# Where the deferred per-head work is flushed inside the two mixer output projections

A Trainium2 kernel in Tile, reviewed for correctness before it was run.

## The reference

~~~python
import math
import jax, jax.numpy as jnp
from jax import lax
import numpy as np
D_MODEL = 2048
BATCH = 1
SEQ = 256
DEPTH = 2
DEC_BATCH = 8
DEC_SEQ = 4
PAST_LEN = 1024
PAGE_SIZE = 128
N_A_LAYERS = DEPTH // 2
N_B_LAYERS = DEPTH - N_A_LAYERS
HGRN_EXPAND = 128
HGRN_HEADS = D_MODEL // HGRN_EXPAND
HGRN_DK = HGRN_EXPAND
HGRN_DV = D_MODEL // HGRN_HEADS
HGRN_WIDTH = HGRN_HEADS * HGRN_DK
HGRN_CHUNK = 16
ATTN_HEAD_DIM = 64
ATTN_Q_HEADS = D_MODEL // ATTN_HEAD_DIM
ATTN_KV_HEADS = max(1, ATTN_Q_HEADS // 8)
ATTN_GROUP = ATTN_Q_HEADS // ATTN_KV_HEADS
WINDOW = 128
ROT_DIM = ATTN_HEAD_DIM // 4
ROPE_THETA = 500000.0
D_FF = int(math.ceil(8 * D_MODEL / 3 / 256)) * 256
RMS_EPS = 1e-6
kernel_name = "yoco_hgrn2_swa_sink_decode_step"
def rmsnorm(x, g):
    xf = x.astype(jnp.float32)
    y = xf * lax.rsqrt(jnp.mean(xf * xf, axis=-1, keepdims=True) + RMS_EPS)
    return (y * g.astype(jnp.float32)).astype(x.dtype)
def swiglu(xn, w_gate_up, w_down):
    gate, up = jnp.split(xn @ w_gate_up, 2, axis=-1)
    return (jax.nn.silu(gate) * up) @ w_down
def rope(x, pos):
    inv = ROPE_THETA ** (-jnp.arange(0, ROT_DIM, 2, dtype=jnp.float32) / ROT_DIM)
    ang = pos.astype(jnp.float32)[:, None] * inv[None, :]
    cos = jnp.cos(ang)[None, :, None, :]
    sin = jnp.sin(ang)[None, :, None, :]
    xr = x[..., :ROT_DIM].astype(jnp.float32)
    x1, x2 = jnp.split(xr, 2, axis=-1)
    rot = jnp.concatenate([x1 * cos - x2 * sin, x2 * cos + x1 * sin], axis=-1)
    return jnp.concatenate([rot.astype(x.dtype), x[..., ROT_DIM:]], axis=-1)
def gla_chunked(q, k, v, log_f, S0):
    B, T, H, DK = q.shape
    DV = v.shape[-1]
    C = math.gcd(T, HGRN_CHUNK)
    n = T // C
    def to_chunks(a):
        return jnp.moveaxis(a.astype(jnp.float32).reshape(B, n, C, *a.shape[2:]), 1, 0)
    tril = jnp.tril(jnp.ones((C, C), dtype=bool))
    def step(S, inp):
        qc, kc, vc, gc = inp
        b = jnp.cumsum(gc, axis=1)
        o_inter = jnp.einsum('bthk,bhkv->bthv', qc * jnp.exp(b), S)
        diff = b[:, :, None] - b[:, None, :]
        decay = jnp.exp(jnp.where(tril[None, :, :, None, None], diff, -jnp.inf))
        scores = jnp.einsum('bthk,bshk,btshk->btsh', qc, kc, decay)
        o_intra = jnp.einsum('btsh,bshv->bthv', scores, vc)
        b_last = b[:, -1]
        S_new = jnp.exp(b_last)[..., None] * S + jnp.einsum(
            'bshk,bshv->bhkv', kc * jnp.exp(b_last[:, None] - b), vc)
        return S_new, o_inter + o_intra
    S, o = lax.scan(step, S0.astype(jnp.float32),
                    (to_chunks(q), to_chunks(k), to_chunks(v), to_chunks(log_f)))
    o = jnp.moveaxis(o, 0, 1).reshape(B, T, H, DV)
    return o.astype(q.dtype), S.astype(S0.dtype)
def hgrn2_mixer(xn, w_in, lb, g_norm, w_out, S0):
    B, T, _ = xn.shape
    q, f, i, g = jnp.split(xn @ w_in, 4, axis=-1)
    q = jax.nn.silu(q).reshape(B, T, HGRN_HEADS, HGRN_DK)
    fg = lb + (1.0 - lb) * jax.nn.sigmoid(f.astype(jnp.float32))
    log_f = jnp.log(fg).reshape(B, T, HGRN_HEADS, HGRN_DK)
    k = (1.0 - fg).astype(xn.dtype).reshape(B, T, HGRN_HEADS, HGRN_DK)
    v = i.reshape(B, T, HGRN_HEADS, HGRN_DV)
    o, S = gla_chunked(q, k, v, log_f, S0)
    o = rmsnorm(o, g_norm.reshape(HGRN_HEADS, HGRN_DV))
    o = o.reshape(B, T, HGRN_WIDTH) * jax.nn.silu(g)
    return o @ w_out, S
def shared_kv(h, kv_norm, w_kv, pos):
    B, T, _ = h.shape
    k, v = jnp.split(rmsnorm(h, kv_norm) @ w_kv, 2, axis=-1)
    k = rope(k.reshape(B, T, ATTN_KV_HEADS, ATTN_HEAD_DIM), pos)
    v = v.reshape(B, T, ATTN_KV_HEADS, ATTN_HEAD_DIM)
    return k, v
def sink_attention(q, k, v, q_pos, k_pos, sinks):
    s = jnp.einsum('bnqhgd,bnkhd->bnhgqk', q, k).astype(jnp.float32) * (ATTN_HEAD_DIM ** -0.5)
    qp = q_pos[:, :, None]
    kp = k_pos[:, None, :]
    mask = (kp >= 0) & (kp <= qp) & (qp - kp < WINDOW)
    s = jnp.where(mask[None, :, None, None], s, -jnp.inf)
    sink = sinks.astype(jnp.float32).reshape(ATTN_KV_HEADS, ATTN_GROUP)[None, None, :, :, None, None]
    m = jnp.maximum(jnp.max(s, axis=-1, keepdims=True), sink)
    p = jnp.exp(s - m)
    p = p / (jnp.sum(p, axis=-1, keepdims=True) + jnp.exp(sink - m))
    return jnp.einsum('bnhgqk,bnkhd->bnqhgd', p.astype(v.dtype), v)
def swa_prompt(xn, w_q, sinks, w_out, k, v, pos):
    B, T, _ = xn.shape
    BLK = WINDOW
    nb = T // BLK
    q = rope((xn @ w_q).reshape(B, T, ATTN_Q_HEADS, ATTN_HEAD_DIM), pos)
    q = q.reshape(B, nb, BLK, ATTN_KV_HEADS, ATTN_GROUP, ATTN_HEAD_DIM)
    pad = ((0, 0), (BLK, 0), (0, 0), (0, 0))
    k_pad, v_pad = jnp.pad(k, pad), jnp.pad(v, pad)
    def band(a):
        return jnp.concatenate([a[:, :T].reshape(B, nb, BLK, *a.shape[2:]),
                                a[:, BLK:].reshape(B, nb, BLK, *a.shape[2:])], axis=2)
    kp_pad = jnp.arange(-BLK, T, dtype=jnp.int32)
    kp = jnp.concatenate([kp_pad[:T].reshape(nb, BLK), kp_pad[BLK:].reshape(nb, BLK)], axis=1)
    o = sink_attention(q, band(k_pad), band(v_pad), pos.reshape(nb, BLK), kp, sinks)
    return o.reshape(B, T, ATTN_Q_HEADS * ATTN_HEAD_DIM) @ w_out
def swa_sample(xn, w_q, sinks, w_out, k_all, v_all, q_pos, k_pos):
    B, T, _ = xn.shape
    q = rope((xn @ w_q).reshape(B, T, ATTN_Q_HEADS, ATTN_HEAD_DIM), q_pos)
    q = q.reshape(B, 1, T, ATTN_KV_HEADS, ATTN_GROUP, ATTN_HEAD_DIM)
    o = sink_attention(q, k_all[:, None], v_all[:, None], q_pos[None], k_pos[None], sinks)
    return o.reshape(B, T, ATTN_Q_HEADS * ATTN_HEAD_DIM) @ w_out
def trunk(x, pos, S_init, past_k, past_v, past_pos,
          norm_mix_pre, norm_mix_post, norm_ffn_pre, norm_ffn_post,
          hgrn_w_in, hgrn_lower_bounds, hgrn_g_norm, hgrn_w_out,
          kv_norm, w_kv, attn_w_q, attn_sinks, attn_w_out,
          ffn_w_gate_up, ffn_w_down):
    lbs = jnp.cumsum(jax.nn.softmax(hgrn_lower_bounds.astype(jnp.float32), axis=0), axis=0)
    h = x
    new_states = []
    k_sh = v_sh = None
    for l in range(DEPTH):
        hn = rmsnorm(h, norm_mix_pre[l])
        if l < N_A_LAYERS:
            mix, S_l = hgrn2_mixer(hn, hgrn_w_in[l], lbs[l], hgrn_g_norm[l], hgrn_w_out[l], S_init[l])
            new_states.append(S_l)
        else:
            j = l - N_A_LAYERS
            if past_k is None:
                mix = swa_prompt(hn, attn_w_q[j], attn_sinks[j], attn_w_out[j], k_sh, v_sh, pos)
            else:
                mix = swa_sample(hn, attn_w_q[j], attn_sinks[j], attn_w_out[j],
                                 jnp.concatenate([past_k, k_sh], axis=1),
                                 jnp.concatenate([past_v, v_sh], axis=1),
                                 pos, jnp.concatenate([past_pos, pos]))
        h = h + rmsnorm(mix, norm_mix_post[l])
        h = h + rmsnorm(swiglu(rmsnorm(h, norm_ffn_pre[l]), ffn_w_gate_up[l], ffn_w_down[l]),
                        norm_ffn_post[l])
        if l == N_A_LAYERS - 1:
            k_sh, v_sh = shared_kv(h, kv_norm, w_kv, pos)
    return h, jnp.stack(new_states), k_sh, v_sh
def setup_inputs(seed: int = 0) -> dict:
    key = jax.random.key(seed)
    ks = jax.random.split(key, 24)
    f32 = jnp.float32
    def w(k, shape, fan_in):
        return jax.random.normal(k, shape, f32) * (fan_in ** -0.5)
    def gain(k, shape):
        return 1.0 + 0.02 * jax.random.normal(k, shape, f32)
    w_buf = min(WINDOW, PAST_LEN)
    return {
        "x_prompt": jax.random.normal(ks[0], (BATCH, SEQ, D_MODEL), f32),
        "x_sample": jax.random.normal(ks[1], (DEC_BATCH, DEC_SEQ, D_MODEL), f32),
        "state_hgrn": jax.random.normal(ks[2], (N_A_LAYERS, DEC_BATCH, HGRN_HEADS, HGRN_DK, HGRN_DV), f32),
        "cache_k_win": jax.random.normal(ks[3], (DEC_BATCH, w_buf, ATTN_KV_HEADS, ATTN_HEAD_DIM), f32),
        "cache_v_win": jax.random.normal(ks[4], (DEC_BATCH, w_buf, ATTN_KV_HEADS, ATTN_HEAD_DIM), f32),
        "norm_mix_pre": gain(ks[5], (DEPTH, D_MODEL)),
        "norm_mix_post": gain(ks[6], (DEPTH, D_MODEL)),
        "norm_ffn_pre": gain(ks[7], (DEPTH, D_MODEL)),
        "norm_ffn_post": gain(ks[8], (DEPTH, D_MODEL)),
        "hgrn_w_in": w(ks[9], (N_A_LAYERS, D_MODEL, 4 * HGRN_WIDTH), D_MODEL),
        "hgrn_lower_bounds": jax.random.normal(ks[10], (N_A_LAYERS + 1, HGRN_WIDTH), f32),
        "hgrn_g_norm": gain(ks[11], (N_A_LAYERS, HGRN_HEADS * HGRN_DV)),
        "hgrn_w_out": w(ks[12], (N_A_LAYERS, HGRN_WIDTH, D_MODEL), HGRN_WIDTH),
        "kv_norm": gain(ks[13], (D_MODEL,)),
        "w_kv": w(ks[14], (D_MODEL, 2 * ATTN_KV_HEADS * ATTN_HEAD_DIM), D_MODEL),
        "attn_w_q": w(ks[15], (N_B_LAYERS, D_MODEL, ATTN_Q_HEADS * ATTN_HEAD_DIM), D_MODEL),
        "attn_sinks": 0.5 * jax.random.normal(ks[16], (N_B_LAYERS, ATTN_Q_HEADS), f32),
        "attn_w_out": w(ks[17], (N_B_LAYERS, ATTN_Q_HEADS * ATTN_HEAD_DIM, D_MODEL), ATTN_Q_HEADS * ATTN_HEAD_DIM),
        "ffn_w_gate_up": w(ks[18], (DEPTH, D_MODEL, 2 * D_FF), D_MODEL),
        "ffn_w_down": w(ks[19], (DEPTH, D_FF, D_MODEL), D_FF),
    }
def reference(x_prompt, x_sample, state_hgrn, cache_k_win, cache_v_win,
              norm_mix_pre, norm_mix_post, norm_ffn_pre, norm_ffn_post,
              hgrn_w_in, hgrn_lower_bounds, hgrn_g_norm, hgrn_w_out,
              kv_norm, w_kv, attn_w_q, attn_sinks, attn_w_out,
              ffn_w_gate_up, ffn_w_down):
    weights = (norm_mix_pre, norm_mix_post, norm_ffn_pre, norm_ffn_post,
               hgrn_w_in, hgrn_lower_bounds, hgrn_g_norm, hgrn_w_out,
               kv_norm, w_kv, attn_w_q, attn_sinks, attn_w_out,
               ffn_w_gate_up, ffn_w_down)
    Bp, Tp, _ = x_prompt.shape
    Ts = x_sample.shape[1]
    pos_p = jnp.arange(Tp, dtype=jnp.int32)
    S0_p = jnp.zeros((N_A_LAYERS, Bp, HGRN_HEADS, HGRN_DK, HGRN_DV), x_prompt.dtype)
    y_prompt, S_p, k_p, v_p = trunk(x_prompt, pos_p, S0_p, None, None, None, *weights)
    w_buf = cache_k_win.shape[1]
    pos_s = PAST_LEN + jnp.arange(Ts, dtype=jnp.int32)
    past_pos = PAST_LEN - w_buf + jnp.arange(w_buf, dtype=jnp.int32)
    y_sample, S_s, k_s, v_s = trunk(x_sample, pos_s, state_hgrn, cache_k_win, cache_v_win, past_pos, *weights)
    w_p = min(WINDOW, Tp)
    return (y_prompt, y_sample, S_p, S_s, k_p[:, Tp - w_p:], v_p[:, Tp - w_p:], k_s, v_s)
_drawn_inputs = setup_inputs
def setup_inputs(seed=0):
    import zlib
    import numpy as np
    out = dict(_drawn_inputs(seed))
    spreads = {}
    factors = {'norm_ffn_post': 3.258,
     'hgrn_g_norm': 2.737,
     'kv_norm': 20.877,
     'attn_sinks': 14.122,
     'cache_k_win': 8.0,
     'cache_v_win': 8.0}
    for name, (base, spread) in spreads.items():
        noise = np.random.default_rng([zlib.crc32(name.encode()), seed]).standard_normal(out[name].shape)
        drawn = base * np.exp(spread * noise) if base else spread * noise
        out[name] = __import__('jax').numpy.asarray(drawn.astype(out[name].dtype))
    for name, factor in factors.items():
        out[name] = (out[name] * factor).astype(out[name].dtype)
    return out
~~~

## The kernel before

This version read memory that it had not written, or went out of bounds:

~~~text
RuntimeError: Attempt to read data for sbuf tensor xa_16713 (id: 1869) accessed memory that's potentially conflicting with
  - xa_16225 (line 94, 
~~~

~~~python
from collections import deque
from contextlib import ExitStack
import numpy as np
import concourse.bass as bass
import concourse.bacc as bacc
import concourse.tile as tile
from concourse import mybir
from concourse.bass_utils import run_bass_kernel_spmd
F32 = mybir.dt.float32
F32R = mybir.dt.float32r
U8 = mybir.dt.uint8
AF = mybir.ActivationFunctionType
ALU = mybir.AluOpType
P = 128
D = 2048
KT = D // P
TP = 256
NB = 8
TS = 32
NT = TP + TS
H = 16
DFF = 5632
NF = DFF // P
HD = 64
NPAIR = 2
WIN = 128
PAST = 1024
EPS = 1e-6
NEG = -1.0e30
ROT = 16
THETA = 500000.0
LEVELS = (1, 2, 4, 8, 16, 32, 64)
G_MIX_PRE, G_MIX_POST, G_FFN_PRE, G_FFN_POST = 0, 32, 64, 96
G_KV, G_GN, G_LB = 128, 144, 160
NG = 192
def trunk(tc, I, O):
    nc = tc.nc
    ctx = ExitStack()
    const = ctx.enter_context(tc.tile_pool(name="const", bufs=1))
    xa = ctx.enter_context(tc.tile_pool(name="xa", bufs=4))
    wr = ctx.enter_context(tc.tile_pool(name="wr", bufs=3))
    wh = ctx.enter_context(tc.tile_pool(name="wh", bufs=5))
    wl = ctx.enter_context(tc.tile_pool(name="wl", bufs=5))
    sc = ctx.enter_context(tc.tile_pool(name="sc", bufs=2))
    pp = ctx.enter_context(tc.tile_pool(name="pp", bufs=5, space=bass.MemoryType.PSUM))
    pm = ctx.enter_context(tc.tile_pool(name="pm", bufs=3, space=bass.MemoryType.PSUM))
    def mm(out, lhsT, rhs, start, stop):
        nc.tensor.matmul(out, lhsT, rhs, start=start, stop=stop, skip_group_check=True)
    def small(name="pm"):
        return pm.tile([P, 512], F32, tag="pm", name=name)
    gains = const.tile([P, NG], F32, name="gains")
    nc.sync.dma_start(gains, I["gains"])
    h = const.tile([P, KT, NT], F32, name="h")
    for q in range(4):
        nc.sync.dma_start(h[:, 4 * q:4 * q + 4, :], I["x"][:, 4 * q:4 * q + 4, :])
    ident = const.tile([P, P], F32, name="ident")
    nc.gpsimd.dma_start(ident, I["ident"])
    ones = const.tile([P, P], F32, name="ones")
    nc.vector.memset(ones, 1.0)
    epsb = const.tile([P, 1], F32, name="epsb")
    nc.vector.memset(epsb, EPS)
    bg = deque()
    def pump(n=1):
        while n > 0 and bg:
            try:
                next(bg[0])
                n -= 1
            except StopIteration:
                bg.popleft()
    def drain():
        while bg:
            pump(1)
    def project(wsrc, xs, nk, steps=1):
        accs = [pp.tile([P, 512], F32, tag="acc", name="acc") for _ in range(4)]
        for c in range(nk // 2):
            raw = wr.tile([P, 2, 512], F32, tag="raw", name="raw")
            nc.sync.dma_start(raw.rearrange("p a b -> p (a b)"), wsrc(c))
            hi = wh.tile([P, 2, 512], F32R, tag="hi", name="hi")
            nc.scalar.copy(hi, raw)
            lo = wl.tile([P, 2, 512], F32R, tag="lo", name="lo")
            nc.vector.tensor_sub(lo, raw, hi.bitcast(F32))
            for kk in range(2):
                kt = 2 * c + kk
                xh, xl = xs(kt)
                for m in range(4):
                    wh_, wl_ = hi[:, kk, m * P:(m + 1) * P], lo[:, kk, m * P:(m + 1) * P]
                    out = accs[m][:, :NT]
                    mm(out, wh_, xh, kt == 0, False)
                    mm(out, wh_, xl, False, False)
                    mm(out, wl_, xh, False, kt == nk - 1)
                pump(steps)
        return [a[:, :NT] for a in accs]
    def operand():
        return xa.tile([P, 8, 2, NT], F32R, tag="xa", name="xa")
    def mix_tile():
        return operand().bitcast(F32).rearrange("p a b n -> p (a b) n")
    def picker(tiles):
        return lambda kt: (tiles[kt // 8][:, kt % 8, 0, :], tiles[kt // 8][:, kt % 8, 1, :])
    def make_x_tile(tiles, kt, gcol):
        xh, xl = picker(tiles)(kt)
        g = gains[:, gcol + kt:gcol + kt + 1]
        nc.scalar.activation(xh, h[:, kt, :], AF.Identity, scale=g)
        nc.vector.scalar_tensor_tensor(xl, h[:, kt, :], g, xh.bitcast(F32), op0=ALU.mult, op1=ALU.subtract)
    def add_square(ss, src, first):
        if first:
            nc.scalar.activation(ss, src, AF.Square)
        else:
            sq = sc.tile([P, NT], F32, tag="sq", name="sq")
            nc.scalar.activation(sq, src, AF.Square)
            nc.vector.tensor_add(ss, ss, sq)
    def rsqrt_mean(out, y0, ms, n):
        nc.scalar.activation(y0, ms, AF.Ln, bias=epsb, scale=1.0 / n)
        nc.scalar.activation(y0, y0, AF.Exp, scale=-0.5)
        nc.vector.tensor_scalar(ms, ms, -0.5 / n, -0.5 * EPS, op0=ALU.mult, op1=ALU.add)
        nc.vector.tensor_mul(ms, ms, y0)
        nc.vector.tensor_mul(ms, ms, y0)
        nc.vector.scalar_tensor_tensor(out, ms, 1.5, y0, op0=ALU.add, op1=ALU.mult)
    def finish_norm(ss, name):
        ps = small()
        mm(ps[:, :NT], ones, ss, True, True)
        ms = sc.tile([P, NT], F32, tag="nms", name="nms", bufs=1)
        nc.vector.tensor_copy(ms, ps[:, :NT])
        y0 = sc.tile([P, NT], F32, tag="ny0", name="ny0", bufs=1)
        r = sc.tile([P, NT], F32, tag=name, name=name, bufs=1)
        rsqrt_mean(r, y0, ms, D)
        return r
    def new_ss():
        return sc.tile([P, NT], F32, tag="ss", name="ss")
    def pre_norm():
        ss = new_ss()
        for kt in range(KT):
            add_square(ss, h[:, kt, :], kt == 0)
        return finish_norm(ss, "rpre")
    def post_norm(mix, ss, gcol, then):
        r = finish_norm(ss, "rpost")
        for kt in range(KT):
            t = sc.tile([P, NT], F32, tag="pn", name="pn")
            nc.vector.scalar_tensor_tensor(t, mix[:, kt, :], gains[:, gcol + kt:gcol + kt + 1], r, op0=ALU.mult, op1=ALU.mult)
            nc.vector.tensor_add(h[:, kt, :], h[:, kt, :], t)
            then(kt)
    def ffn(l, x, r, mix):
        parts = [16, 16, 12]
        ss = new_ss()
        base = 0
        for pi, n in enumerate(parts):
            act = [operand() for _ in range((n + 7) // 8)]
            pick = picker(act)
            for g in range(n // 2):
                gi = (base + 2 * g) // 2
                accs = project(lambda c: I["w_gu"][l, gi, c], picker(x), KT)
                for a in range(2):
                    t1 = sc.tile([P, NT], F32, tag="f1", name="f1")
                    nc.vector.tensor_mul(t1, accs[2 * a], r)
                    nc.scalar.activation(t1, t1, AF.Silu)
                    t2 = sc.tile([P, NT], F32, tag="f2", name="f2")
                    nc.vector.tensor_mul(t2, accs[2 * a + 1], r)
                    nc.vector.tensor_mul(t2, t2, t1)
                    ah, al = pick(2 * g + a)
                    nc.scalar.copy(ah, t2)
                    nc.vector.tensor_sub(al, t2, ah.bitcast(F32))
            for mg in range(4):
                kc0 = base // 2
                accs = project(lambda c: I["w_dn"][l, mg, kc0 + c], pick, n)
                for m in range(4):
                    dst = mix[:, 4 * mg + m, :]
                    if pi == 0:
                        nc.scalar.copy(dst, accs[m])
                    else:
                        nc.vector.tensor_add(dst, accs[m], dst)
                    if pi == len(parts) - 1:
                        add_square(ss, dst, mg == 0 and m == 0)
            base += n
        return ss
    def out_proj(wname, o, mix, steps):
        ss = new_ss()
        for mg in range(4):
            accs = project(lambda c: I[wname][mg, c], picker(o), KT, steps=steps)
            for m in range(4):
                add_square(ss, accs[m], mg == 0 and m == 0)
                nc.scalar.copy(mix[:, 4 * mg + m, :], accs[m])
        return ss
    x = [operand(), operand()]
    for kt in range(KT):
        make_x_tile(x, kt, G_MIX_PRE)
    r = pre_norm()
    lb = const.tile([P, 4, H], F32, name="lb")
    b0, b1 = gains[:, G_LB:G_LB + H], gains[:, G_LB + H:G_LB + 2 * H]
    nc.vector.tensor_max(lb[:, 0, :], b0, b1)
    nc.vector.tensor_sub(lb[:, 1, :], b0, lb[:, 0, :])
    nc.vector.tensor_sub(lb[:, 2, :], b1, lb[:, 0, :])
    nc.scalar.activation(lb[:, 1:3, :], lb[:, 1:3, :], AF.Exp)
    nc.vector.tensor_add(lb[:, 0, :], lb[:, 1, :], lb[:, 2, :])
    nc.vector.reciprocal(lb[:, 3, :], lb[:, 0, :])
    nc.vector.tensor_mul(lb[:, 0, :], lb[:, 1, :], lb[:, 3, :])
    nc.vector.tensor_scalar(lb[:, 1, :], lb[:, 0, :], -1.0, 1.0, op0=ALU.mult, op1=ALU.add)
    with tc.tile_pool(name="hg", bufs=2) as hg:
        lmask = hg.tile([P, 7, 2, 64], U8, name="lmask", bufs=1)
        nc.gpsimd.dma_start(lmask, I["lmask"])
        imask = hg.tile([P, 2, P], U8, name="imask", bufs=1)
        nc.gpsimd.dma_start(imask, I["imask"])
        bmask = hg.tile([TS, NB], F32, name="bmask", bufs=1)
        nc.gpsimd.dma_start(bmask, I["bmask"])
        scores, scores_s = [], []
        for z in range(2):
            t = hg.tile([P, 3 * P], F32, name=f"sc{z}", bufs=1)
            nc.gpsimd.memset(t, 0.0)
            scores.append(t)
            t = hg.tile([TS, TS], F32, name=f"scs{z}", bufs=1)
            nc.gpsimd.memset(t, 0.0)
            scores_s.append(t)
        o_op = [operand(), operand()]
        o_pick = picker(o_op)
        batch = []
        def gate_norm(items):
            n = len(items)
            ssb = hg.tile([P, 2, NT], F32, tag="ssb", name="ssb", bufs=1)
            for j, (_, o_sb, _) in enumerate(items):
                sq = sc.tile([P, NT], F32, tag="sq", name="sq")
                nc.scalar.activation(sq, o_sb, AF.Square)
                ps = small()
                mm(ps[:, :NT], ones, sq, True, True)
                nc.scalar.copy(ssb[:, j, :], ps[:, :NT])
                yield
            y0 = hg.tile([P, 2, NT], F32, tag="y0", name="y0", bufs=1)
            rsqrt_mean(y0[:, :n, :], y0[:, :n, :], ssb[:, :n, :], P)
            yield
            for j, (hd, o_sb, gs) in enumerate(items):
                nc.vector.scalar_tensor_tensor(o_sb, o_sb, gains[:, G_GN + hd:G_GN + hd + 1], y0[:, j, :], op0=ALU.mult, op1=ALU.mult)
                nc.vector.tensor_mul(o_sb, o_sb, gs)
                oh, ol = o_pick(hd)
                nc.scalar.copy(oh, o_sb)
                nc.vector.tensor_sub(ol, o_sb, oh.bitcast(F32))
                yield
        def evacuate(hd, accs, r):
            fg = hg.tile([P, NT], F32, tag="fg", name="fg")
            nc.vector.tensor_mul(fg, accs[1], r)
            nc.scalar.activation(fg, fg, AF.Sigmoid)
            q = hg.tile([P, NT], F32, tag="q", name="q")
            nc.vector.tensor_mul(q, accs[0], r)
            s = sc.tile([P, NT], F32, tag="f1", name="sig")
            nc.scalar.activation(s, q, AF.Sigmoid)
            v = sc.tile([P, NT], F32, tag="f2", name="v")
            nc.vector.tensor_mul(v, accs[2], r)
            gs = hg.tile([P, NT], F32, tag="gs", name="gs", bufs=3)
            nc.vector.tensor_mul(gs, accs[3], r)
            s2 = sc.tile([P, NT], F32, tag="f1", name="sig2")
            nc.scalar.activation(s2, gs, AF.Sigmoid)
            nc.vector.tensor_scalar(fg, fg, lb[:, 1, hd:hd + 1], lb[:, 0, hd:hd + 1], op0=ALU.mult, op1=ALU.add)
            k = hg.tile([P, NT], F32, tag="k", name="k")
            nc.vector.tensor_scalar(k, fg, -1.0, 1.0, op0=ALU.mult, op1=ALU.add)
            nc.vector.tensor_mul(q, q, s)
            nc.vector.tensor_mul(gs, gs, s2)
            return q, fg, k, v, gs
        def recurrence(hd, q, fg, k, v, gs, s0):
            scp, scs = scores[hd % 2], scores_s[hd % 2]
            blk = scp.rearrange("p (a c) -> p a c", a=3)
            ps = small()
            for t in range(2):
                nc.tensor.transpose(ps[:, t * P:(t + 1) * P], v[:, t * P:(t + 1) * P], ident)
            nc.tensor.transpose(ps[:TS, 2 * P:3 * P], v[:, TP:NT], ident)
            vt = hg.tile([P, 2, P], F32, tag="vt", name="vt")
            nc.scalar.copy(vt.rearrange("p a b -> p (a b)"), ps[:, :2 * P])
            vs = hg.tile([TS, P], F32, tag="vs", name="vs")
            nc.scalar.copy(vs, ps[:TS, 2 * P:3 * P])
            vb = hg.tile([TS, NB, P], F32, tag="vb", name="vb", bufs=1)
            nc.vector.tensor_tensor(vb, vs.unsqueeze(1).broadcast_to([TS, NB, P]), bmask.unsqueeze(2).broadcast_to([TS, NB, P]), op=ALU.mult)
            yield
            ps = small()
            for t in range(2):
                mm(ps[:, t * P:(t + 1) * P], k[:, t * P:(t + 1) * P], q[:, t * P:(t + 1) * P], t == 0, True)
            mm(ps[:TS, TP:NT], k[:, TP:NT], q[:, TP:NT], False, True)
            nc.vector.copy_predicated(blk[:, 0:2, :], imask, ps[:, :TP].rearrange("p (a c) -> p a c", a=2))
            nc.vector.copy_predicated(scs, imask[:TS, 0, :TS], ps[:TS, TP:NT])
            nc.vector.tensor_mul(q, q, fg)
            yield
            T, tw = fg, NT
            tt = hg.tile([P, NT], F32, tag="tt", name="tt")
            toff = 0
            t4 = None
            for li, B in enumerate(LEVELS):
                ps = small()
                for t in range(2):
                    rhs = q[:, t * P:(t + 1) * P].rearrange("p (j two b) -> p j two b", two=2, b=B)[:, :, 1, :]
                    mm(ps[:, t * 64:(t + 1) * 64].rearrange("p (j b) -> p j b", b=B), k[:, t * P:(t + 1) * P], rhs, t == 0, True)
                if B < 4:
                    rhs = q[:, TP:NT].rearrange("p (j two b) -> p j two b", two=2, b=B)[:, :, 1, :]
                    mm(ps[:TS, 128:144].rearrange("p (j b) -> p j b", b=B), k[:, TP:NT], rhs, False, True)
                dst = scp[:, :2 * P].rearrange("p (j two b) -> p j two b", two=2, b=B)[:, :, 1, :]
                nc.vector.copy_predicated(dst, lmask[:, li].rearrange("p t c -> p (t c)").rearrange("p (j b) -> p j b", b=B),
                                          ps[:, :128].rearrange("p (j b) -> p j b", b=B))
                if B < 4:
                    dst = scs.rearrange("p (j two b) -> p j two b", two=2, b=B)[:, :, 1, :]
                    nc.vector.copy_predicated(dst, lmask[:TS, li, 0, :16].rearrange("p (j b) -> p j b", b=B),
                                              ps[:TS, 128:144].rearrange("p (j b) -> p j b", b=B))
                W = NT if B < 4 else TP
                nb = W // (2 * B)
                Tv = T[:, :2 * nb].rearrange("p (j two) -> p j two", two=2)
                kv = k[:, :W].rearrange("p (j two b) -> p j two b", two=2, b=B)
                qv = q[:, :W].rearrange("p (j two b) -> p j two b", two=2, b=B)
                nc.vector.tensor_mul(kv[:, :, 0, :], kv[:, :, 0, :], Tv[:, :, 1:2].broadcast_to([P, nb, B]))
                nc.vector.tensor_mul(qv[:, :, 1, :], qv[:, :, 1, :], Tv[:, :, 0:1].broadcast_to([P, nb, B]))
                Tn = tt[:, toff:toff + nb]
                toff += nb
                nc.vector.tensor_mul(Tn, Tv[:, :, 0], Tv[:, :, 1])
                T = Tn
                if B == 2:
                    t4 = Tn[:, 64:72]
                yield
            ps = small()
            mm(ps[:, :P], k[:, :P], q[:, P:TP], True, True)
            nc.scalar.copy(blk[:, 2, :], ps[:, :P])
            nc.vector.tensor_scalar_mul(k[:, :P], k[:, :P], T[:, 1:2])
            yield
            ps = small()
            for t in range(2):
                nc.tensor.transpose(ps[:, t * P:(t + 1) * P], k[:, t * P:(t + 1) * P], ident)
            nc.tensor.transpose(ps[:TS, 2 * P:3 * P], k[:, TP:NT], ident)
            ktk = hg.tile([P, 2, P], F32, tag="ktk", name="ktk", bufs=1)
            nc.scalar.copy(ktk.rearrange("p a b -> p (a b)"), ps[:, :2 * P])
            kts = hg.tile([TS, P], F32, tag="kts", name="kts", bufs=1)
            nc.scalar.copy(kts, ps[:TS, 2 * P:3 * P])
            yield
            ps = small()
            mm(ps[:, :TP].rearrange("p (a c) -> p a c", a=2), vt[:, 0, :], blk[:, 0::2, :], True, False)
            mm(ps[:, P:TP], vt[:, 1, :], blk[:, 1, :], False, True)
            mm(ps[:, TP:NT], vs, scs, False, False)
            for b in range(NB):
                mm(ps[:, TP + 4 * b:TP + 4 * b + 4], s0[:, b, :], q[:, TP + 4 * b:TP + 4 * b + 4], False, True)
            o_sb = hg.tile([P, NT], F32, tag="o", name="o", bufs=3)
            nc.scalar.copy(o_sb, ps[:, :NT])
            yield
            ps = small()
            mm(ps[:, :P], ktk[:, 0, :], vt[:, 0, :], True, False)
            mm(ps[:, :P], ktk[:, 1, :], vt[:, 1, :], False, True)
            sp = hg.tile([P, P], F32, tag="sp", name="sp", bufs=1)
            nc.scalar.copy(sp, ps[:, :P])
            nc.gpsimd.dma_start(O["sp"][hd], sp)
            yield
            sn = hg.tile([P, NB, P], F32, tag="sn", name="sn", bufs=1)
            for half in range(2):
                ps = small()
                mm(ps.rearrange("p (b c) -> p b c", b=4), kts, vb[:, 4 * half:4 * half + 4, :], True, True)
                for bq in range(4):
                    b = 4 * half + bq
                    nc.vector.scalar_tensor_tensor(sn[:, b, :], s0[:, b, :], t4[:, b:b + 1], ps[:, bq * P:(bq + 1) * P], op0=ALU.mult, op1=ALU.add)
                yield
            nc.gpsimd.dma_start(O["ss"][hd], sn)
            batch.append((hd, o_sb, gs))
            if len(batch) == 2:
                items = list(batch)
                batch.clear()
                yield from gate_norm(items)
        for hd in range(H):
            s0 = hg.tile([P, NB, P], F32, tag="s0", name="s0")
            nc.gpsimd.dma_start(s0, I["s0"][hd])
            accs = project(lambda c: I["w_in"][hd, c], picker(x), KT)
            drain()
            vals = evacuate(hd, accs, r)
            bg.append(recurrence(hd, *vals, s0))
        mix = mix_tile()
        ss = out_proj("w_oh", o_op, mix, 2)
        drain()
    x = [operand(), operand()]
    post_norm(mix, ss, G_MIX_POST, lambda kt: make_x_tile(x, kt, G_FFN_PRE))
    r = pre_norm()
    with tc.tile_pool(name="mixa", bufs=1) as mp:
        mix = mp.tile([P, KT, NT], F32, name="mix")
        ss = ffn(0, x, r, mix)
        xkv = [operand(), operand()]
        post_norm(mix, ss, G_FFN_POST, lambda kt: make_x_tile(xkv, kt, G_KV))
    r = pre_norm()
    with tc.tile_pool(name="at", bufs=2) as at:
        tab = at.tile([P, 2, NT], F32, name="tab", bufs=1)
        nc.gpsimd.dma_start(tab, I["rope"])
        pmask = at.tile([P, 3 * P], F32, name="pmask", bufs=1)
        nc.gpsimd.dma_start(pmask, I["pmask"])
        smask = at.tile([P, 2, 160], F32, name="smask", bufs=1)
        nc.gpsimd.dma_start(smask, I["smask"])
        sink_p = at.tile([P, NPAIR, 8, 2, 2], F32, name="sink_p", bufs=1)
        nc.gpsimd.dma_start(sink_p, I["sink_p"])
        sink_s = at.tile([P, NPAIR, 2, 2], F32, name="sink_s", bufs=1)
        nc.gpsimd.dma_start(sink_s, I["sink_s"])
        kc = at.tile([P, NPAIR, NB, WIN], F32, name="kc", bufs=1)
        nc.gpsimd.dma_start(kc, I["kc"])
        vc = at.tile([P, NB, 4 * HD], F32, name="vc", bufs=1)
        nc.gpsimd.dma_start(vc, I["vc"])
        perm = [(i + 8) % 16 if i < 16 else i for i in range(32)]
        accs = project(lambda c: I["w_kv"][c], picker(xkv), KT)
        for z in range(2):
            nc.vector.tensor_mul(tab[:, z, :], tab[:, z, :], r)
        kk = at.tile([P, NPAIR, NT], F32, name="kk", bufs=1)
        def rotate(acc, t1, t2):
            nc.vector.stream_shuffle(t2, acc, perm)
            nc.vector.tensor_mul(t1, acc, tab[:, 0, :])
            nc.vector.tensor_mul(t2, t2, tab[:, 1, :])
        vtok = at.tile([P, 2, 4 * HD], F32, name="vtok", bufs=1)
        vnew = at.tile([TS, 4 * HD], F32, name="vnew", bufs=1)
        for a in range(2):
            t1 = sc.tile([P, NT], F32, tag="f1", name="t1")
            t2 = sc.tile([P, NT], F32, tag="f2", name="t2")
            rotate(accs[a], t1, t2)
            nc.vector.tensor_add(kk[:, a, :], t1, t2)
            nc.gpsimd.dma_start(O["k"][a], kk[:, a, P:NT])
        for a in range(2):
            v = sc.tile([P, NT], F32, tag="f1", name="v")
            nc.vector.tensor_mul(v, accs[2 + a], r)
            nc.gpsimd.dma_start(O["v"][a], v[:, P:NT])
            ps = small()
            for t in range(2):
                nc.tensor.transpose(ps[:, t * P:(t + 1) * P], v[:, t * P:(t + 1) * P], ident)
            nc.tensor.transpose(ps[:TS, 2 * P:3 * P], v[:, TP:NT], ident)
            nc.scalar.copy(vtok[:, :, a * P:(a + 1) * P], ps[:, :2 * P].rearrange("p (a b) -> p a b", a=2))
            nc.scalar.copy(vnew[:, a * P:(a + 1) * P], ps[:TS, 2 * P:3 * P])
        x = [operand(), operand()]
        for kt in range(KT):
            make_x_tile(x, kt, G_MIX_PRE + KT)
        for z in range(2):
            nc.vector.tensor_scalar_mul(tab[:, z, :], tab[:, z, :], HD ** -0.5)
        o_op = [operand(), operand()]
        def softmax_tail(s, mx, sink, segs):
            st = at.tile([P, 4, 4], F32, tag="st", name="st")
            nc.vector.tensor_max(mx, mx, sink)
            nc.vector.tensor_sub(st[:, 1, :], sink, mx)
            nc.vector.tensor_scalar_mul(mx, mx, -1.0)
            nc.scalar.activation(st[:, 1, :], st[:, 1, :], AF.Exp)
            for n, ap in enumerate(segs):
                nc.scalar.activation(ap, ap, AF.Exp, bias=mx[:, n:n + 1], accum_out=st[:, 0, n:n + 1])
            nc.vector.tensor_add(st[:, 0, :], st[:, 0, :], st[:, 1, :])
            nc.vector.reciprocal(st[:, 2, :], st[:, 0, :])
            for n, ap in enumerate(segs):
                nc.gpsimd.tensor_scalar_mul(ap, ap, st[:, 2, n:n + 1])
        def add_max(out, ps, mask, acc):
            nc.vector.tensor_tensor_reduce(out, ps, mask, 1.0, 0.0, ALU.add, ALU.max, accum_out=acc)
        def prompt_heads(pair, j, q):
            s = at.tile([P, 2, 3 * P], F32, tag="s", name="s")
            mx = at.tile([P, 4], F32, tag="mx", name="mx")
            for par in range(2):
                rows = slice(64 * par, 64 * par + 64)
                ps = small()
                mm(ps[:, :P], q[rows, :P], kk[rows, pair, :P], True, True)
                mm(ps[:, P:3 * P], q[rows, P:TP], kk[rows, pair, :TP], False, True)
                add_max(s[:, par, :P], ps[:, :P], pmask[:, :P], mx[:, 2 * par:2 * par + 1])
                add_max(s[:, par, P:], ps[:, P:3 * P], pmask[:, P:], mx[:, 2 * par + 1:2 * par + 2])
            softmax_tail(s, mx, sink_p[:, pair, j].rearrange("p a b -> p (a b)"),
                         [s[:, 0, :P], s[:, 0, P:], s[:, 1, :P], s[:, 1, P:]])
            yield
            yield
            pts = []
            for par in range(2):
                ps = small()
                for z in range(3):
                    nc.tensor.transpose(ps[:, z * P:(z + 1) * P], s[:, par, z * P:(z + 1) * P], ident)
                pt = at.tile([P, 3 * P], F32, tag="pt", name="pt")
                nc.scalar.copy(pt, ps[:, :3 * P])
                pts.append(pt)
            yield
            po = small()
            for par in range(2):
                rows = slice(64 * par, 64 * par + 64)
                hc = (2 * pair + par) * HD
                mm(po[rows, :TP], vtok[:, 0, hc:hc + HD], pts[par][:, :TP], True, False)
                mm(po[rows, P:TP], vtok[:, 1, hc:hc + HD], pts[par][:, TP:], False, True)
            oh, ol = o_op[pair][:, j, 0, :TP], o_op[pair][:, j, 1, :TP]
            nc.scalar.copy(oh, po[:, :TP])
            nc.vector.tensor_sub(ol, po[:, :TP], oh.bitcast(F32))
            yield
        def sample_heads(pair, qs):
            qv = qs.rearrange("p b j i -> p (b j i)")
            s = at.tile([P, 4, 160], F32, tag="ssm", name="ssm", bufs=1)
            mx = at.tile([P, 4], F32, tag="mx", name="mx")
            for par in range(2):
                rows = slice(64 * par, 64 * par + 64)
                for hb in range(2):
                    n = 2 * par + hb
                    ps = small()
                    mm(ps[:, WIN:160], qv[rows, hb * P:(hb + 1) * P], kk[rows, pair, TP:NT], True, True)
                    for bq in range(4):
                        b = 4 * hb + bq
                        mm(ps[32 * bq:32 * bq + 32, :WIN], qv[rows, 32 * b:32 * b + 32], kc[rows, pair, b, :], False, True)
                    add_max(s[:, n, :], ps[:, :160], smask[:, hb, :], mx[:, n:n + 1])
                    yield
            softmax_tail(s, mx, sink_s[:, pair].rearrange("p a b -> p (a b)"), [s[:, n, :] for n in range(4)])
            yield
            yield
            po = small()
            for par in range(2):
                rows = slice(64 * par, 64 * par + 64)
                hc = (2 * pair + par) * HD
                for hb in range(2):
                    n = 2 * par + hb
                    ps = small()
                    nc.tensor.transpose(ps[:, :P], s[:, n, :WIN], ident)
                    nc.tensor.transpose(ps[:TS, P:2 * P], s[:, n, WIN:], ident)
                    pt = at.tile([P, 3 * P], F32, tag="pt", name="pt")
                    nc.scalar.copy(pt[:, :P], ps[:, :P])
                    nc.scalar.copy(pt[:TS, P:2 * P], ps[:TS, P:2 * P])
                    mm(po[rows, hb * P:(hb + 1) * P], vnew[:, hc:hc + HD], pt[:TS, P:2 * P], hb == 0, False)
                    for bq in range(4):
                        b = 4 * hb + bq
                        mm(po[rows, 32 * b:32 * b + 32], vc[:, b, hc:hc + HD], pt[:, 32 * bq:32 * bq + 32], False, True)
                    yield
            oh = o_op[pair][:, :, 0, TP:NT].rearrange("p j (b i) -> p b j i", b=NB)
            ol = o_op[pair][:, :, 1, TP:NT].rearrange("p j (b i) -> p b j i", b=NB)
            pv = po[:, :TP].rearrange("p (b j i) -> p b j i", b=NB, j=8)
            for j in range(8):
                nc.scalar.copy(oh[:, :, j, :], pv[:, :, j, :])
                nc.vector.tensor_sub(ol[:, :, j, :], pv[:, :, j, :], oh[:, :, j, :].bitcast(F32))
            yield
        qs = None
        for qg in range(4):
            pair = qg // 2
            accs = project(lambda c: I["w_q"][qg, c], picker(x), KT, steps=2)
            drain()
            if qg % 2 == 0:
                qs = at.tile([P, NB, 8, 4], F32, tag="qs", name="qs")
            for m in range(4):
                j = 4 * (qg % 2) + m
                t1 = sc.tile([P, NT], F32, tag="f1", name="t1")
                t2 = sc.tile([P, NT], F32, tag="f2", name="t2")
                rotate(accs[m], t1, t2)
                q = at.tile([P, TP], F32, tag="q", name="q", bufs=4)
                nc.vector.tensor_add(q, t1[:, :TP], t2[:, :TP])
                nc.vector.tensor_add(qs[:, :, j, :], t1[:, TP:].rearrange("p (b i) -> p b i", b=NB), t2[:, TP:].rearrange("p (b i) -> p b i", b=NB))
                bg.append(prompt_heads(pair, j, q))
            if qg % 2 == 1:
                bg.append(sample_heads(pair, qs))
        mix = mix_tile()
        ss = out_proj("w_oa", o_op, mix, 3)
        drain()
    x = [operand(), operand()]
    post_norm(mix, ss, G_MIX_POST + KT, lambda kt: make_x_tile(x, kt, G_FFN_PRE + KT))
    r = pre_norm()
    with tc.tile_pool(name="mixb", bufs=1) as mp:
        mix = mp.tile([P, KT, NT], F32, name="mix")
        ss = ffn(1, x, r, mix)
        post_norm(mix, ss, G_FFN_POST + KT, lambda kt: nc.sync.dma_start(O["y"][:, kt, :], h[:, kt, :]))
    ctx.close()
def chunks(w, mt):
    k, m = w.shape
    ng = len(mt) // 4
    t = w.reshape(k // 256, 2, P, m // P, P)[:, :, :, mt, :].reshape(k // 256, 2, P, ng, 512)
    return np.ascontiguousarray(t.transpose(3, 0, 2, 1, 4)).reshape(ng, k // 256, P, 1024)
def cols(v):
    return np.asarray(v).reshape(-1, KT, P).transpose(2, 0, 1).reshape(P, -1)
def shape_constants():
    c = {}
    c["ident"] = np.eye(P, dtype=np.float32)
    s = np.arange(P)[:, None]
    lm = np.zeros((P, 7, 2, 64), np.uint8)
    for li, B in enumerate(LEVELS):
        t = np.arange(P).reshape(-1, 2, B)[:, 1, :].reshape(-1)[None, :]
        ok = (s // (2 * B) == t // (2 * B)) & ((s // B) % 2 == 0)
        lm[:, li, :, :] = ok[:, None, :]
    c["lmask"] = lm
    c["imask"] = np.ascontiguousarray(np.broadcast_to(np.eye(P, dtype=np.uint8)[:, None, :], (P, 2, P)))
    c["bmask"] = (np.arange(TS)[:, None] // 4 == np.arange(NB)[None, :]).astype(np.float32)
    pos = np.concatenate([np.arange(TP), np.tile(PAST + np.arange(4), NB)]).astype(np.float32)
    inv = (np.float32(THETA) ** (-np.arange(0, ROT, 2, dtype=np.float32) / np.float32(ROT))).astype(np.float32)
    ang = (pos[None, :] * inv[:, None]).astype(np.float32)
    cs, sn = np.cos(ang), np.sin(ang)
    one = np.zeros((HD, 2, NT), np.float32)
    one[:, 0] = 1.0
    one[0:8, 0], one[8:16, 0] = cs, cs
    one[0:8, 1], one[8:16, 1] = -sn, sn
    c["rope"] = np.concatenate([one, one], 0).astype(np.float32)
    t = np.arange(P)[:, None]
    k = np.arange(P)[None, :]
    ok = np.concatenate([k <= t, k > t, k <= t], 1)
    c["pmask"] = np.where(ok, 0.0, NEG).astype(np.float32)
    i = (np.arange(P) % 4)[:, None]
    sm = np.zeros((P, 2, 160), np.float32)
    for hb in range(2):
        b = 4 * hb + np.arange(P)[:, None] // 32
        n = np.arange(TS)[None, :]
        new = (n // 4 == b) & (n % 4 <= i)
        sm[:, hb] = np.where(np.concatenate([k > i, new], 1), 0.0, NEG)
    c["smask"] = sm
    return c
def kernel(**inputs):
    a = {n: np.asarray(v) for n, v in inputs.items()}
    A = shape_constants()
    xs = np.concatenate([a["x_prompt"].reshape(TP, D), a["x_sample"].reshape(TS, D)], 0)
    A["x"] = np.ascontiguousarray(xs.T.reshape(KT, P, NT).transpose(1, 0, 2))
    A["gains"] = np.ascontiguousarray(np.concatenate([cols(a[n]) for n in (
        "norm_mix_pre", "norm_mix_post", "norm_ffn_pre", "norm_ffn_post", "kv_norm", "hgrn_g_norm", "hgrn_lower_bounds")], 1))
    A["w_in"] = chunks(a["hgrn_w_in"][0], [16 * s + hd for hd in range(H) for s in range(4)])
    A["w_oh"] = chunks(a["hgrn_w_out"][0], list(range(KT)))
    A["w_gu"] = np.stack([chunks(a["ffn_w_gate_up"][l], [s * NF + 2 * g + e for g in range(NF // 2) for e in range(2) for s in range(2)]) for l in range(2)])
    A["w_dn"] = np.stack([chunks(a["ffn_w_down"][l], list(range(KT))) for l in range(2)])
    A["w_kv"] = chunks(a["w_kv"], list(range(4)))[0]
    heads = [8 * (2 * pair + par) + j for pair in range(NPAIR) for j in range(8) for par in range(2)]
    wq = a["attn_w_q"][0].reshape(D, 32, HD)[:, heads, :].reshape(D, D)
    A["w_q"] = chunks(wq, list(range(KT)))
    wo = a["attn_w_out"][0].reshape(32, HD, D)[heads].reshape(D, D)
    A["w_oa"] = chunks(wo, list(range(KT)))
    A["s0"] = np.ascontiguousarray(a["state_hgrn"][0].transpose(1, 2, 0, 3))
    ck = a["cache_k_win"].reshape(NB, WIN, NPAIR, 2, HD)
    A["kc"] = np.ascontiguousarray(ck.transpose(3, 4, 2, 0, 1)).reshape(P, NPAIR, NB, WIN)
    A["vc"] = np.ascontiguousarray(a["cache_v_win"].transpose(1, 0, 2, 3)).reshape(WIN, NB, 4 * HD)
    sk = a["attn_sinks"][0].reshape(NPAIR, 2, 8)
    A["sink_p"] = np.ascontiguousarray(np.broadcast_to(sk.transpose(0, 2, 1)[None, :, :, :, None], (P, NPAIR, 8, 2, 2)))
    sr = np.broadcast_to(sk.transpose(2, 0, 1)[None, :, None, :, :, None], (4, 8, 4, NPAIR, 2, 2))
    A["sink_s"] = np.ascontiguousarray(sr).reshape(P, NPAIR, 2, 2)
    outs = {"y": (P, KT, NT), "sp": (H, P, P), "ss": (H, P, NB, P), "k": (NPAIR, P, 160), "v": (NPAIR, P, 160)}
    nc = bacc.Bacc("TRN2", target_bir_lowering=False, num_devices=1)
    I = {n: nc.dram_tensor(n + "_in", v.shape, mybir.dt.from_np(v.dtype), kind="ExternalInput").ap() for n, v in A.items()}
    O = {n: nc.dram_tensor(n + "_out", s, F32, kind="ExternalOutput").ap() for n, s in outs.items()}
    with tile.TileContext(nc) as tc:
        trunk(tc, I, O)
    res = run_bass_kernel_spmd(nc, [{n + "_in": v for n, v in A.items()}], core_ids=[0]).results[0]
    R = {n: np.asarray(res[n + "_out"]).reshape(s) for n, s in outs.items()}
    y = R["y"].transpose(2, 1, 0).reshape(NT, D)
    kvs = []
    for n in ("k", "v"):
        t = R[n].reshape(4, HD, 160).transpose(2, 0, 1)
        kvs.append((np.ascontiguousarray(t[:P]).reshape(1, WIN, 4, HD), np.ascontiguousarray(t[P:]).reshape(NB, 4, 4, HD)))
    return (np.ascontiguousarray(y[:TP]).reshape(1, TP, D), np.ascontiguousarray(y[TP:]).reshape(NB, 4, D),
            R["sp"].reshape(1, 1, H, P, P), np.ascontiguousarray(R["ss"].transpose(2, 0, 1, 3)).reshape(1, NB, H, P, P),
            kvs[0][0], kvs[1][0], kvs[0][1], kvs[1][1])
~~~

## The change

The output projections of the HGRN mixer and of the attention mixer run while the last heads are still being finished by background generators. The change gives `project` an optional contraction index, `drain_at`, at which all pending background work is emitted before that operand tile is read. The HGRN projection flushes at tile 14. The attention projection flushes at tile 8 and pumps four steps per tile instead of three, so the last heads still overlap the first half of the projection without its reading an operand that is not yet complete.

~~~diff
--- before.py
+++ after.py
@@ -69,9 +69,9 @@
                 bg.popleft()
     def drain():
         while bg:
             pump(1)
-    def project(wsrc, xs, nk, steps=1):
+    def project(wsrc, xs, nk, steps=1, drain_at=None):
         accs = [pp.tile([P, 512], F32, tag="acc", name="acc") for _ in range(4)]
         for c in range(nk // 2):
             raw = wr.tile([P, 2, 512], F32, tag="raw", name="raw")
             nc.sync.dma_start(raw.rearrange("p a b -> p (a b)"), wsrc(c))
@@ -80,8 +80,10 @@
             lo = wl.tile([P, 2, 512], F32R, tag="lo", name="lo")
             nc.vector.tensor_sub(lo, raw, hi.bitcast(F32))
             for kk in range(2):
                 kt = 2 * c + kk
+                if kt == drain_at:
+                    drain()
                 xh, xl = xs(kt)
                 for m in range(4):
                     wh_, wl_ = hi[:, kk, m * P:(m + 1) * P], lo[:, kk, m * P:(m + 1) * P]
                     out = accs[m][:, :NT]
@@ -170,12 +172,12 @@
                     if pi == len(parts) - 1:
                         add_square(ss, dst, mg == 0 and m == 0)
             base += n
         return ss
-    def out_proj(wname, o, mix, steps):
+    def out_proj(wname, o, mix, steps, drain_at):
         ss = new_ss()
         for mg in range(4):
-            accs = project(lambda c: I[wname][mg, c], picker(o), KT, steps=steps)
+            accs = project(lambda c: I[wname][mg, c], picker(o), KT, steps=steps, drain_at=drain_at)
             for m in range(4):
                 add_square(ss, accs[m], mg == 0 and m == 0)
                 nc.scalar.copy(mix[:, 4 * mg + m, :], accs[m])
         return ss
@@ -357,10 +359,9 @@
             drain()
             vals = evacuate(hd, accs, r)
             bg.append(recurrence(hd, *vals, s0))
         mix = mix_tile()
-        ss = out_proj("w_oh", o_op, mix, 2)
-        drain()
+        ss = out_proj("w_oh", o_op, mix, 2, 14)
     x = [operand(), operand()]
     post_norm(mix, ss, G_MIX_POST, lambda kt: make_x_tile(x, kt, G_FFN_PRE))
     r = pre_norm()
     with tc.tile_pool(name="mixa", bufs=1) as mp:
@@ -524,10 +525,9 @@
                 bg.append(prompt_heads(pair, j, q))
             if qg % 2 == 1:
                 bg.append(sample_heads(pair, qs))
         mix = mix_tile()
-        ss = out_proj("w_oa", o_op, mix, 3)
-        drain()
+        ss = out_proj("w_oa", o_op, mix, 4, 8)
     x = [operand(), operand()]
     post_norm(mix, ss, G_MIX_POST + KT, lambda kt: make_x_tile(x, kt, G_FFN_PRE + KT))
     r = pre_norm()
     with tc.tile_pool(name="mixb", bufs=1) as mp:
~~~

## The check

The check is the build for the chip, then a run in the instruction-level simulator with its race detector on. The run must end, and the outputs must be finite and agree with the reference within bounds. The ways it can end:

A. it passes
B. a data race: two accesses to the same memory (SBUF, PSUM or DRAM) that nothing orders, a PSUM bank conflict among them
C. a semaphore race: a wait that different increments can meet, or an increment or clear that is not ordered with a wait and can change what the wait sees
D. deadlock or hang: instructions wait on each other for ever, whether the build finds the cycle, the simulator stops, or the run times out
E. NaN or inf turns up in an output or on the way
F. wrong values: finite, but they differ from the reference by more than the check allows
G. a read of memory that was never written or still holds another tile's data, or an access out of bounds
H. the build refuses the kernel: no space, an operand or instruction that the hardware rules do not allow, or a check of the builder such as low-precision accumulation
I. the chip stops the program with an error

## The review, before the run

**Operand tiles read by `out_proj` (highest risk).** Tile orders a read only after writes that come earlier in code order, so every slice of `o_op` must be emitted before `xs(kt)` uses it.

Attention: when `out_proj` starts, `bg` holds four `prompt_heads` at 4 yields each and one `sample_heads`. The latter has 4 score yields, 2 after the softmax, 4 in the `po` loop and 1 at the end, so 11. The total is 27 steps, all writing `o_op[1]`, which is first read at kt = 8. At three steps per tile only 24 had run, so the sample columns `TP:NT` of `o_op[1]` were read unwritten. That fits the reported read of an `xa` tile over an older one, since `o_op` inherits the slots of `xkv`. Now 8 × 4 = 32 steps run first, and `if kt == drain_at: drain()` stands before `xh, xl = xs(kt)`. `o_op[0]` is complete earlier: its 27 steps fit in the 32 of the qg = 2 projection, and `drain()` follows.

HGRN: head 15's recurrence has 15 yields plus 5 in `gate_norm`, so 20. At two per tile it is done after kt = 9, and kt = 14 is the first tile it writes. Heads 12 and 13 are flushed after the hd = 14 projection.

**Removed trailing `drain()`.** The flush falls inside mg = 0 and nothing is appended later, so `bg` is empty before pool `hg` or `at` closes. Later mg passes drain an empty queue. Other callers keep `drain_at=None`, which never equals a `kt`.

**`xa` slots (4).** `x` holds two and `o_op` two. `mix` is first written after mg = 0 ends, in a slot freed by `x`, whose last reader is the preceding projection. The next `x` pair takes the other old `x` slot and one from `o_op`. The first FFN part takes the remaining `o_op` slot and that of `mix`. Layer 0 follows the same pattern and had already run.

**PSUM.** `pp` 5 plus `pm` 3 is 8 banks. The projection holds four `acc` tiles. Background work uses `pm`, at most `po` plus rotating `ps` tiles, and only `bg[0]` advances, so no two generators compete. An early flush cannot wait on an accumulator.

**Written bits.** In `sample_heads`, `po[rows, ...]` starts at `hb == 0` and clears the two quadrants of that `par`. The `hb == 1` matmul overwrites clear bits, and the `vc` matmuls then accumulate onto set ones. Score tiles start once over all 128 partitions, then fill `:WIN` with clear bits.

**SBUF reuse in `at`.** `pt` has 2 buffers for two live tiles, `q` has 4 per group, and `qs` is filled over two groups before `sample_heads`. All entries of `st` and `mx` that are read are written.

**Indices and masks.** Score row 32·bq + 4·j + i matches `smask` and `sink_s`. The cached-key mask `k > i` equals the window condition. `pmask` blocks match `pt` columns. `heads` ordering matches `wq`, `wo` and `hc`. FFN parts 16, 16, 12 match `kc0` of 0, 8, 16.

**Numerics.** `add_max` passes 0.0 as its scalar. If that seeds the maximum, the shift is only larger, and the sinks are far from making `exp(sink - m)` underflow, so the reciprocal stays finite. In the HGRN tree, `tt` needs 144+72+32+16+8+4+2 = 278 of 288 columns, and `t4` is columns 64:72 of the B = 2 level.

**Reach of the earlier run.** The earlier run stopped at the attention output projection. What follows is a second use of `post_norm`, `pre_norm` and `ffn`, plus the `y` stores.

The place that deserves the least trust is the attention hand-over at kt = 8. The count (32 against 27) and the explicit drain each close it independently. The remaining doubt is the final comparison, which the previous version never reached.

Chances: A 0.88, B 0.02, C 0.01, D 0.02, E 0.01, F 0.03, G 0.02, H 0.01, I 0.00.

Forecast: A

## The result

The version passed the check.

## Why

**The attention hand-over at tile 8.** When `out_proj("w_oa", ...)` begins, `bg` holds four `prompt_heads` generators and one `sample_heads` generator. A `prompt_heads` generator has 4 yields and `sample_heads` has 4 + 2 + 4 + 1 = 11, so 4 × 4 + 11 = 27 steps must be emitted. `pump` charges a step only for a successful `next`; a `StopIteration` costs nothing.

The sample columns of `o_op[1]` are written in step 27, by `nc.scalar.copy(oh[:, :, j, :], ...)` and the subtraction after it. `o_op[1]` is first read at kt = 8, through `tiles[kt // 8]` in `picker`.

The earlier try decides this place. At three steps per tile, eight tiles had emitted 24 steps, and step 27 came only in the `pump` after the tile-8 matmuls. The matmuls at kt = 8 therefore read `TP:NT` of a slice whose writes came later in code order, and Tile had nothing to make them wait for. The tool reported a read of `xa_16713` in conflict with `xa_16225 (line 94,`. Line 94 of that version is the `xa.tile` call in `operand()`, which creates every `xa` tile, `o_op` among them.

Now `if kt == drain_at:` and `drain()` stand before `xh, xl = xs(kt)`, and the eight pumps ahead of that point allow 8 × 4 = 32 steps, so all 27 are out and the flush finds an empty queue. Every write of `o_op[1]` precedes its first read in code order, so Tile orders the two.

Three small slips would have broken it again:
- With `drain_at` at 9 and three steps, the tile-8 read would still come first.
- With three steps, a flush placed after the matmuls of its tile would be too late.
- With three steps, a flush tied to kt = 8 of a later `mg` would have left the first `mg` wrong.

None of these was run.

**The HGRN hand-over.** Head 15 has 15 yields in `recurrence` and 5 in `gate_norm`, so 20. Two steps per tile finish them after kt = 9, before tiles 14 and 15 are read. The flush at 14 finds an empty queue, and this part behaves as it did before.

**The removed closing `drain()`.** Nothing is appended to `bg` inside `out_proj`, so from the flush point in the first `mg` it stays empty until the pool closes. No generator is left to allocate from `hg` or `at` after those pools close.

**Slots during the flush.** A flush at kt = 8 that still had work would come while chunk 4 holds its `raw`, `hi` and `lo` tiles and four `acc` banks are open. The generators take none of those tags. They use `pm` (3 banks), pools `hg` and `at`, tag `sq` of `sc`, which `add_square` uses in `out_proj` after each `project` call and not inside it, and the `o_op` tiles, which already hold their slots. No background step waits for a slot that the projection holds.

**PSUM bits.** In `sample_heads` the first `po` matmul of each `par` has start at `hb == 0` and covers that `par`'s two quadrants. The second half overwrites clear bits and the `vc` matmuls add. This was not changed, but the earlier run gave no comparison of values. The pass supplies it.

**What is not settled.** Four steps alone, or the flush alone, would each satisfy the count; neither was run separately. The message does not name the instruction that read, so the link to tile 8 rests on the count and on the pass after this change. No timing is shown.

## On a chip

The accumulation groups depend on a start matmul clearing written bits per bank and per 32-partition quadrant. The Trainium skill's page "PSUM — Partial Sum Buffer" reports that as measured on trn2 and says a mistake there gives wrong numbers without an error. The activation tables and the F32R products also meet real hardware only on a chip, and nothing shown says how closely the simulator follows them.

## The review in hindsight

The forecast was right. The deciding step was counting generator yields against pumped steps: 27 needed, 24 emitted before, up to 32 allowed now, with the flush standing ahead of `xs(kt)`. That explained the earlier failure and closed it in the same count. Following the queue to its end also showed that dropping the last `drain()` was safe before the pools closed.

One statement was firmer than its support. "`o_op` inherits the slots of `xkv`" is an inference about slot choice. The tool message shows only that the older tile also came from line 94, the `xa.tile` call in `operand()`. The conclusion did not depend on it, since a read emitted before its write is wrong whichever tile held the slot.

The review could also have said how narrow the old fault was. Only the reads at kt = 8 came too early, because step 27 was emitted in the `pump` right after that tile's matmuls.

## What to carry to other kernels

Where a generator queue is emitted between the steps of a consumer, count the steps needed up to the last write and compare them with the steps emitted before the first read of that operand. Tile orders a read only after writes that come earlier in code order, so a shortfall of a few steps can become a read of bytes that were never written or that belong to another tile. An explicit flush just before the first dependent read keeps the order right even if the step rate changes. When the flush moves, check also that the queue is empty before the pools its work allocates from are closed.
